# A change to a kernel

A Trainium2 kernel in Tile. Each change is traced through the code before it is run; then its result is given, and at the end why.

## The inputs

From the reference program:

~~~python
D_MODEL = 1024
BATCH = 1
SEQ = 256
DEPTH = 1
DEC_BATCH = 1
DEC_SEQ = 256
PAST_LEN = 128
HEAD_DIM = 64
N_HEADS_A = 8
N_KV_A = 2
WIN_A = 128
DILATED_GROUPS = ((128, 1), (512, 4), (2048, 16))
HB_PER_GROUP = 4
N_HEADS_B = HB_PER_GROUP * len(DILATED_GROUPS)
N_HEADS_M = 4
HEAD_DIM_M = 128
N_MEM = 256
D_FF = 4 * D_MODEL
NUM_BUCKETS = 32
MAX_DIST = 1024
N_BIAS_HEADS = N_HEADS_A + N_HEADS_B
EPS = 1e-6
NEG = -1e30
W_A = N_HEADS_A * HEAD_DIM
W_KV_A = N_KV_A * HEAD_DIM
W_B = N_HEADS_B * HEAD_DIM
W_B_OUT = HB_PER_GROUP * HEAD_DIM
W_M = N_HEADS_M * HEAD_DIM_M
IN_SPLITS = (W_A, W_KV_A, W_KV_A, W_B, W_B, W_B, W_M, D_MODEL, D_MODEL, D_MODEL)
N_IN = sum(IN_SPLITS)
kernel_name = "hybrid_gated_local_dilated_memory_encoder"
_drawn_inputs = setup_inputs
def setup_inputs(seed: int = 0) -> dict:
    key = jax.random.key(seed)
    ks = jax.random.split(key, 20)
    f32 = jnp.float32
    def dense(k, shape):
        return jax.random.normal(k, shape, f32) * (shape[-2] ** -0.5)
    def gain(k, shape):
        return 1.0 + 0.1 * jax.random.normal(k, shape, f32)
    return {
        "x_prompt": jax.random.normal(ks[0], (BATCH, SEQ, D_MODEL), f32),
        "x_sample": jax.random.normal(ks[1], (DEC_BATCH, DEC_SEQ, D_MODEL), f32),
        "mem_prompt": jax.random.normal(ks[2], (BATCH, N_MEM, D_MODEL), f32),
        "mem_sample": jax.random.normal(ks[3], (DEC_BATCH, N_MEM, D_MODEL), f32),
        "rel_bias": 0.5 * jax.random.normal(ks[4], (NUM_BUCKETS, N_BIAS_HEADS), f32),
        "norm1_g": gain(ks[5], (DEPTH, D_MODEL)),
        "w_in": dense(ks[6], (DEPTH, D_MODEL, N_IN)),
        "mem_norm_g": gain(ks[7], (DEPTH, D_MODEL)),
        "w_mem_kv": dense(ks[8], (DEPTH, D_MODEL, 2 * W_M)),
        "sink_logit": 0.5 * jax.random.normal(ks[9], (DEPTH, N_HEADS_A), f32),
        "w_branch_a": dense(ks[10], (DEPTH, W_A, D_MODEL)),
        "w_branch_b": dense(ks[11], (DEPTH, W_B_OUT, D_MODEL)),
        "w_branch_m": dense(ks[12], (DEPTH, W_M, D_MODEL)),
        "w_out": dense(ks[13], (DEPTH, D_MODEL, D_MODEL)),
        "norm2_g": gain(ks[14], (DEPTH, D_MODEL)),
        "w_up": dense(ks[15], (DEPTH, D_MODEL, D_FF)),
        "w_down": dense(ks[16], (DEPTH, D_FF, D_MODEL)),
        "final_norm_g": gain(ks[17], (D_MODEL,)),
    }
def setup_inputs(seed=0):
    import zlib
    import numpy as np
    out = dict(_drawn_inputs(seed))
    spreads = {}
    factors = {'mem_norm_g': 6.249, 'sink_logit': 42.251, 'rel_bias': 3.676}
    for name, (base, spread) in spreads.items():
        noise = np.random.default_rng([zlib.crc32(name.encode()), seed]).standard_normal(out[name].shape)
        drawn = base * np.exp(spread * noise) if base else spread * noise
        out[name] = __import__('jax').numpy.asarray(drawn.astype(out[name].dtype))
    for name, factor in factors.items():
        out[name] = (out[name] * factor).astype(out[name].dtype)
    return out
~~~

## The kernel

This version passes the check below.

~~~python
import math
from contextlib import ExitStack
import numpy as np
import concourse.bass as bass
import concourse.tile as tile
from concourse import mybir
from concourse._compat import with_exitstack
F32 = mybir.dt.float32
F32R = mybir.dt.float32r
AF = mybir.ActivationFunctionType
ALU = mybir.AluOpType
AX = mybir.AxisListType
P = 128
D = 1024
KD = D // P
T = 512
NT = T // P
S = 256
EPS = 1e-6
NEG = -1e30
DIL = 4
NH_A, NH_B = 8, 4
NPH = 2 * DIL - 1
PH = 128
HD, HD_M = 64, 128
def _t5_bucket(rel):
    half = 16
    ret = (rel > 0).astype(np.int32) * half
    n = np.abs(rel)
    max_exact = half // 2
    large = max_exact + (np.log(np.maximum(n, 1) / max_exact) / np.log(1024 / max_exact)
                         * (half - max_exact)).astype(np.int32)
    large = np.minimum(large, half - 1)
    return (ret + np.where(n < max_exact, n, large)).astype(np.int32)
def _constants():
    n = np.arange(PH) - 63
    off = DIL * n[None, :] + np.arange(NPH)[:, None] - (DIL - 1)
    oh = np.zeros((36, NPH, PH), np.float32)
    b = _t5_bucket(off)
    for i in range(32):
        oh[i] = b == i
    oh[32] = np.abs(off) > 128
    oh[33] = np.abs(off) > 64
    oh[34] = 0.0
    oh[35] = off % 16 != 0
    neg = np.zeros((4, 20), np.float32)
    for kind, (h0, n) in enumerate(((0, 8), (8, 4), (12, 4), (16, 4))):
        neg[kind, h0:h0 + n] = NEG
    return oh, neg
class InOrder:
    def __init__(self, tc, engine):
        self.tc, self.engine = tc, engine
    def __getattr__(self, name):
        method = getattr(self.engine, name)
        def call(*args, **kw):
            return self.tc.keep_in_program_order(method(*args, **kw))
        return call
@with_exitstack
def encoder_kernel(ctx: ExitStack, tc: tile.TileContext, a: dict, out: bass.AP):
    nc = tc.nc
    V, A, E = (InOrder(tc, e) for e in (nc.vector, nc.scalar, nc.tensor))
    G, SP = nc.gpsimd, nc.sync
    sb = ctx.enter_context(tc.tile_pool(name="sb", bufs=1))
    ps = ctx.enter_context(tc.tile_pool(name="ps", bufs=8, space=bass.MemoryType.PSUM))
    dr = ctx.enter_context(tc.tile_pool(name="dr", bufs=1, space=bass.MemoryType.DRAM))
    stages = ExitStack()
    at = [stages.enter_context(tc.tile_pool(name="at", bufs=1))]
    ctx.callback(stages.close)
    cnt = [0]
    def nm(s):
        cnt[0] += 1
        return f"{s}{cnt[0]}"
    def s4(s="s"):
        return sb.tile([P, 2, T], F32R, tag="s4", name=nm(s), bufs=21)
    def h2(s="h", dt=F32):
        return sb.tile([P, T], dt, tag="h2", name=nm(s), bufs=20)
    def bank(s="ps"):
        return ps.tile([P, 512], F32, tag="ps", name=nm(s))
    def const(s, shape, dt=F32):
        return sb.tile(shape, dt, name=s, tag=s, bufs=1)
    def small(s, n, bufs=6):
        return sb.tile([P, n], F32, tag=s, name=nm(s), bufs=bufs)
    def f(x):
        return x.bitcast(F32)
    def wide(s):
        return at[0].tile([P, 512], F32, tag="bias", name=nm(s), bufs=3, padded_shape=[P, 768])
    PHS = ((0, 4), (4, NPH))
    oh = [wide("oh") for _ in PHS]
    ones = const("ones", [P, P])
    V.memset(ones, 1.0)
    gains = const("gains", [P, 3, KD])
    SP.dma_start(gains, a["gains"])
    ident = const("ident", [P, P])
    tab = const("tab", [36, 20])
    sink = const("sink", [P, NH_A])
    mhalf = const("mhalf", [P, NT])
    V.memset(mhalf, -0.5)
    def load_consts():
        SP.dma_start(ident, a["ident"])
        SP.dma_start(tab[0:32], a["rel_bias"])
        SP.dma_start(tab[32:36], a["neg"])
        SP.dma_start(sink, bass.AP(tensor=a["sink"].tensor, offset=a["sink"].offset, ap=[[0, P], [1, NH_A]]))
        for (f0, f1), o in zip(PHS, oh):
            SP.dma_start(o[0:36, :(f1 - f0) * PH], a["onehot"][:, f0 * PH:f1 * PH])
    p = bank("warm")
    for i in range(12):
        E.matmul(p[:, :P], ones, ones, start=True, stop=True)
    units = []
    def unit(fn, *srcs):
        units.append((fn, srcs))
    def raw_tile():
        return sb.tile([P, 1024], F32, tag="raw", name=nm("raw"), bufs=2)
    def w_tile():
        return sb.tile([P, 1024], F32R, tag="w", name=nm("w"), bufs=10)
    sub = [V]
    def halves(raw, hi, lo, c):
        A.activation(hi[:, c], raw[:, c], AF.Copy)
        sub[0].tensor_tensor(lo[:, c], raw[:, c], f(hi[:, c]), op=ALU.subtract)
    def chunk(src, n=1024):
        raw, hi, lo = raw_tile(), w_tile(), w_tile()
        SP.dma_start(raw[:, :n], src)
        halves(raw, hi, lo, slice(0, n))
        return hi, lo
    ahead = [1]
    def run():
        need = [(i, s) for i, (_, srcs) in enumerate(units) for s in srcs]
        got, at = [[] for _ in units], 0
        done = 0
        for i, (fn, srcs) in enumerate(units):
            done += len(srcs)
            for fetch in (True, False):
                while at < min(len(need), done + (0 if fetch else ahead[0])):
                    u, s = need[at]
                    got[u].append(s[0]() if callable(s[0]) else chunk(*s))
                    at += 1
                if fetch:
                    fn(*got[i])
    def mm3(o, wh, wl, xh, xl, first, last, more=False):
        E.matmul(o, wh, xh, start=first, stop=False, skip_group_check=more)
        E.matmul(o, wh, xl, start=False, stop=False, skip_group_check=more)
        E.matmul(o, wl, xh, start=False, stop=last, skip_group_check=more)
    def fm(w, X, o):
        n = len(X)
        for k in range(n):
            c = slice(k * P, (k + 1) * P)
            mm3(o, w[0][:, c], w[1][:, c], X[k][:, 0], X[k][:, 1], k == 0, k == n - 1)
    def tm(X, srcs, n, after):
        kk = KD // len(srcs)
        banks = []
        def step(w, i, ts=range(NT)):
            if i == 0:
                banks.extend(bank() for _ in range(NT))
            for t in ts:
                for j in range(kk):
                    k = i * kk + j
                    c = slice(t * P, (t + 1) * P)
                    wc = slice(j * n, (j + 1) * n)
                    mm3(banks[t][:, :n], X[k][:, 0, c], X[k][:, 1, c], w[0][:, wc], w[1][:, wc],
                        k == 0, k == KD - 1)
                if i == len(srcs) - 1:
                    after(t, banks[t][:, :n])
        return [(lambda w, ts=range(NT), i=i: step(w, i, ts), (src, kk * n)) for i, src in enumerate(srcs)]
    def two(src, hi, lo, scale=None):
        A.activation(hi, src, AF.Copy, scale=1.0 if scale is None else scale)
        if scale is None:
            V.tensor_tensor(lo, src, f(hi), op=ALU.subtract)
        else:
            V.scalar_tensor_tensor(lo, src, scale, f(hi), op0=ALU.mult, op1=ALU.subtract)
    def square(accs, r, k, keep=False):
        q = h2("sq") if keep else r
        A.activation(q, r, AF.Square)
        if k < 2:
            accs.append(q)
        else:
            (G, V)[k % 2].tensor_tensor(accs[k % 2], accs[k % 2], q, op=ALU.add)
    def rstd_of(accs, name):
        p = bank()
        for t in range(NT):
            for i in range(2):
                E.matmul(p[:, t:t + 1], accs[i][:, t * P:(t + 1) * P], ones[:, 0:1], start=(i == 0), stop=(i == 1))
        ms = const(name + "ms", [P, NT])
        V.tensor_scalar(ms, p[:, :NT], 1.0 / D, EPS, op0=ALU.mult, op1=ALU.add)
        rp = const(name + "rp", [P, NT])
        G.tensor_tensor(rp, ms, mhalf, op=ALU.pow)
        dg = h2(name + "d")
        V.tensor_tensor(dg.rearrange("p (t c) -> p t c", c=P),
                        ident.unsqueeze(1).to_broadcast([P, NT, P]),
                        rp.unsqueeze(2).to_broadcast([P, NT, P]), op=ALU.mult)
        return rp, dg
    def rows_of(dg):
        p = bank()
        E.matmul(p, ones, dg, start=True, stop=True)
        rf = h2("rf")
        A.activation(rf, p, AF.Copy)
        return rf
    XM, RM, RX, X = [], [], [], []
    MK, MV, mr, pk, xs = [], [], [], [], []
    later = []
    def mem_load(*ks):
        for k in ks:
            r = h2("mr")
            SP.dma_start(r, a["memT"][:, k])
            RM.append(r)
    def mem_split(*ks):
        for k in ks:
            x = s4("m")
            A.activation(x[:, 0], RM[k], AF.Copy, scale=gains[:, 1, k:k + 1])
            V.scalar_tensor_tensor(x[:, 1], RM[k], gains[:, 1, k:k + 1], f(x[:, 0]), op0=ALU.mult,
                                   op1=ALU.subtract)
            XM.append(x)
    def mem_k(w, i, j):
        k = 2 * i + j
        if k == 0:
            pk.extend(bank() for _ in range(4))
        x = XM[k]
        if k == 0:
            for n, (i, xi) in enumerate(((0, 0), (1, 0), (0, 1))):
                for h in range(4):
                    E.matmul(pk[h], w[i][:, h * P:(h + 1) * P], x[:, xi], start=(n == 0), stop=False)
            return
        for h in range(4):
            c = slice(j * 512 + h * P, j * 512 + (h + 1) * P)
            mm3(pk[h], w[0][:, c], w[1][:, c], x[:, 0], x[:, 1], k == 0, k == KD - 1)
    def x_load(*ks):
        for k in ks:
            r = h2("xr")
            SP.dma_start(r, a["xT"][:, k])
            RX.append(r)
    def mem_start():
        msq = []
        ws = [(raw_tile() if i < 2 else sb.tile([P, 1024], F32, tag="s4", name=nm("raw"), bufs=21),
               w_tile(), w_tile()) for i in range(3)]
        two = (slice(0, 512), slice(512, 1024))
        both = slice(0, 1024)
        def w_load(i, cs=(both,)):
            for c in cs:
                (SP if i else A).dma_start(ws[i][0][:, c], a["w_mem"][i][:, c])
        w_load(0, two)
        mem_load(0, 1, 2, 3)
        w_load(1)
        mem_load(4, 5)
        w_load(2)
        mem_load(6, 7)
        load_consts()
        x_load(0, 1, 2, 3)
        for k in range(2):
            halves(*ws[0], two[k])
            mem_split(k)
            mem_k(ws[0][1:], 0, k)
        mem_split(2, 3)
        halves(*ws[1], both)
        ws.append((raw_tile(), w_tile(), w_tile()))
        w_load(3)
        x_load(4, 5, 6, 7)
        mem_k(ws[1][1:], 1, 0)
        mem_k(ws[1][1:], 1, 1)
        mem_split(4, 5)
        halves(*ws[2], both)
        for k in range(4):
            square(msq, RM[k], k)
        mem_k(ws[2][1:], 2, 0)
        mem_k(ws[2][1:], 2, 1)
        mem_split(6, 7)
        for k in range(4, KD):
            square(msq, RM[k], k)
        halves(*ws[3], both)
        mem_k(ws[3][1:], 3, 0)
        rp, dg = rstd_of(msq, "m")
        return ws[3], rp, dg
    def mem_last(w, rp, dg):
        mem_k(w[1:], 3, 1)
        mr.extend((rp, rows_of(dg)))
    st = []
    unit(lambda: st.extend(mem_start()))
    unit(lambda: mem_last(*st))
    def mem_keys():
        for h in range(4):
            m = h2("mk")
            V.tensor_tensor(m, pk[h], mr[1], op=ALU.mult)
            MK.append(m)
    def mem_keys_split():
        for h in range(4):
            x = s4("mk")
            two(MK[h], x[:, 0], x[:, 1])
            MK[h] = x
    unit(mem_keys)
    def mem_v(t, p):
        m = s4("mv")
        two(p, m[:, 0], m[:, 1], mr[0][:, t:t + 1])
        MV.append(m)
    vu = tm(XM, [a["w_mem"][4 + i] for i in range(4)], 512, lambda t, p: later.append(lambda: mem_v(t, p)))
    def x_rows():
        xs.append(rows_of(xs[2][1]))
    def x_split(*ks):
        for k in ks:
            if k < KD:
                r = RX[k]
                V.scalar_tensor_tensor(r, r, gains[:, 0, k:k + 1], xs[3], op0=ALU.mult, op1=ALU.mult)
            if k:
                r, x = RX[k - 1], s4("x")
                A.activation(x[:, 0], r, AF.Copy)
                V.tensor_tensor(x[:, 1], r, f(x[:, 0]), op=ALU.subtract)
                X.append(x)
    def x_squares():
        for k in range(KD):
            square(xs, RX[k], k, True)
    unit(x_squares)
    unit(*vu[0])
    scr = dr.tile([20, NPH, PH], F32, name="scr")
    def tables():
        for (f0, f1), o in zip(PHS, oh):
            w = (f1 - f0) * PH
            p = bank()
            E.matmul(p[0:20, :w], tab, o[0:36, :w], start=True, stop=True)
            ts = wide("tb")
            V.tensor_copy(ts[0:20, :w], p[0:20, :w])
            tbs.append(ts)
    tbs = []
    def spread():
        for (f0, f1), ts in zip(PHS, tbs):
            for ph in range(f0, f1):
                n = 20 if ph == NPH // 2 else 12
                c = slice((ph - f0) * PH, (ph - f0 + 1) * PH)
                G.dma_start(scr[0:n, ph], ts[0:n, c])
    unit(tables)
    unit(lambda: xs.append(rstd_of(xs, "x")))
    held = []
    unit(lambda w: (held.append(w), vu[1][0](w, (0, 1))), vu[1][1])
    unit(spread)
    unit(x_rows)
    unit(lambda: x_split(0, 1))
    unit(lambda: vu[1][0](held[0], (2, 3)))
    unit(lambda: x_split(2, 3, 4))
    unit(lambda: ahead.__setitem__(0, 2))
    unit(*vu[2])
    unit(lambda: x_split(5, 6, 7, 8))
    unit(*vu[3])
    def bias_rows(dst, h, hstep, nh, ph, nph):
        src = bass.AP(tensor=scr.tensor, offset=scr.offset + (h * NPH + ph) * PH,
                      ap=[[1, 64], [hstep * NPH * PH, nh], [PH, nph], [1, 64]])
        SP.dma_start(dst.rearrange("p h (r j) -> p h r j", j=64), src)
    def sm_tile():
        return at[0].tile([P, 2, 384], F32, tag="sp", name=nm("sp"), bufs=3)
    def bias_tile():
        return at[0].tile([P, 2, 384], F32, tag="bias", name=nm("bias"), bufs=3)
    biases = []
    def fetch_bias(h, dilated):
        bt = bias_tile()
        for rq in range(4):
            i, rl = divmod(rq, 2)
            ro = slice(rl * 64, (rl + 1) * 64)
            bias_rows(bt[ro, i:i + 1, :S], 8 * dilated + h, 1, 1, 3 - rq, 4)
            if dilated:
                bias_rows(bt[ro, i:i + 1, S:].rearrange("p i (g k) -> p (i g) k", g=2), 12 + h, 4, 2, 3, 1)
        biases.append(bt)
    def exps(s, src, w, st, scale=1.0):
        for i in range(2):
            A.activation(s[:, i, :w], src(i), AF.Exp, bias=st[:, i:i + 1], scale=scale,
                         accum_out=st[:, 2 + i:3 + i])
    def norm(s, w, st):
        V.reciprocal(st[:, 6:8], st[:, 2:4])
        G.tensor_tensor(s[:, :, :w], s[:, :, :w], st[:, 6:8].unsqueeze(2).to_broadcast([P, 2, w]), op=ALU.mult)
    def turn(s, k0, n):
        b = bank("tp")
        for k in range(n):
            for i in range(2):
                E.transpose(b[:, (2 * k + i) * P:(2 * k + i + 1) * P], s[:, i, (k0 + k) * P:(k0 + k + 1) * P],
                            ident)
        return b
    OM, OA, OB = [None] * 4, [None] * 4, [None] * 2
    q_m, q_a, k_a, VA, VB, V12, QB = {}, {}, {}, [], [], {}, {}
    HALF = (slice(0, 64), slice(64, 128))
    def att_m(h, b):
        r = {}
        def s0():
            q = q_m[h]
            p = bank("sc").rearrange("p (i k) -> p i k", i=2)
            for i in range(2):
                c, k = slice(b * S + i * P, b * S + (i + 1) * P), slice(b * S, (b + 1) * S)
                mm3(p[:, i], q[:, 0, c], q[:, 1, c], MK[h][:, 0, k], MK[h][:, 1, k], True, True)
            s, st = sm_tile(), small("st", 8)
            sc = HD_M ** -0.5
            V.tensor_reduce(st[:, 4:6], p, axis=AX.X, op=ALU.max)
            V.tensor_scalar(st[:, 0:2], st[:, 4:6], -sc, None, op0=ALU.mult)
            exps(s, lambda i: p[:, i], S, st, sc)
            r["s"], r["norm"] = s, lambda: norm(s, S, st)
        def s1():
            r["t"] = turn_two(r["s"])
        def s2():
            o = bank("o")
            for k in range(2):
                v, c, t = MV[2 * b + k], slice(h * P, (h + 1) * P), r["t"][:, :, k * S:(k + 1) * S]
                mm3(o[:, :S], v[:, 0, c], v[:, 1, c], t[:, 0], t[:, 1], k == 0, k == 1)
            if b == 0:
                OM[h] = s4("om")
            c = slice(b * S, (b + 1) * S)
            two(o[:, :S], OM[h][:, 0, c], OM[h][:, 1, c])
        return s0, lambda: r["norm"](), s1, s2
    def by64(x):
        return x.rearrange("p (r j) -> p r j", j=64)
    def turned(x):
        x = by64(x)
        return bass.AP(tensor=x.tensor, offset=x.offset + 63, ap=[*x.ap[:-1], [-1, 64]])
    def split_q(p, scale):
        QQ = s4("qq")
        for e in range(2):
            A.activation(by64(QQ[HALF[e], e]), turned(p[HALF[e]]), AF.Copy, scale=scale)
        for e in range(2):
            u, l = HALF[e], HALF[1 - e]
            V.scalar_tensor_tensor(by64(QQ[l, e]), turned(p[u]), scale, by64(f(QQ[u, e])), op0=ALU.mult,
                                   op1=ALU.subtract)
        return QQ
    def split_k(p):
        KK, KL = s4("kk"), s4("kl")
        for e in range(2):
            for d in range(2):
                A.activation(KK[HALF[d], e], p[HALF[e]], AF.Copy)
        for e in range(2):
            for d in range(2):
                V.tensor_tensor(KL[HALF[d], e], p[HALF[e]], f(KK[HALF[d], e]), op=ALU.subtract)
        return KK, KL
    def scores(o, QQ, KKL, e, b, i):
        c = slice(b * S + i * P, b * S + (i + 1) * P)
        k = slice(b * S, (b + 1) * S)
        for n, K in enumerate(KKL):
            E.matmul(o, QQ[:, e, c], K[:, e, k], start=(n == 0), stop=(n == 1))
    def turn_two(s):
        t = at[0].tile([P, 2, 512], F32R, tag="pT", name=nm("pT"), bufs=2)
        two(turn(s, 0, 2), t[:, 0], t[:, 1])
        return t
    def values(o, v, t, k, last):
        for n in range(2):
            E.matmul(o, v[k], t[:, n, k * S:(k + 1) * S], start=(k == n == 0), stop=last and n == 1)
    def head_out(o, r, O, e, b):
        if b == 0:
            r["sum"] = h2("sum")
        x = h2("lo")
        A.activation(x[HALF[0], :S], o[HALF[1], :S], AF.Copy)
        V.tensor_tensor(turned(r["sum"][HALF[e], b * S:(b + 1) * S]), by64(o[HALF[0], :S]), by64(x[HALF[0], :S]),
                        op=ALU.add)
        if b:
            h = r["sum"][HALF[e]]
            G.tensor_copy(O[HALF[e], 0], h)
            G.tensor_tensor(O[HALF[e], 1], h, f(O[HALF[e], 0]), op=ALU.subtract)
    def att_a(j, e):
        both = {}
        h = j + 4 * e
        def one(b):
            r = {}
            def s0():
                if b == 0:
                    both["bias"] = biases.pop(0)
                p = bank("sc").rearrange("p (i k) -> p i k", i=2)
                s, st = sm_tile(), small("st", 8)
                for i in range(2):
                    scores(p[:, i], q_a[j], k_a[0], e, b, i)
                for i in range(2):
                    V.tensor_tensor_reduce(s[:, i, :S], p[:, i], both["bias"][:, i, :S], scale=1.0,
                                           scalar=sink[:, h:h + 1], op0=ALU.add, op1=ALU.max,
                                           accum_out=st[:, 4 + i:5 + i])
                V.tensor_scalar(st[:, 0:2], st[:, 4:6], -1.0, None, op0=ALU.mult)
                exps(s, lambda i: s[:, i, :S], S, st)
                A.activation(st[:, 4:6], st[:, 0:2], AF.Exp, bias=sink[:, h:h + 1])
                V.tensor_tensor(st[:, 2:4], st[:, 2:4], st[:, 4:6], op=ALU.add)
                r["s"], r["norm"] = s, lambda: norm(s, S, st)
            def s1():
                r["t"] = turn_two(r["s"])
            def s2():
                o = bank("o")
                for k in range(2):
                    values(o[:, :S], [VA[2 * b + i][:, e] for i in range(2)], r["t"], k, k == 1)
                if OA[j] is None:
                    OA[j] = s4("oa")
                head_out(o, both, OA[j], e, b)
            return s0, lambda: r["norm"](), s1, s2
        return [one(b) for b in range(2)]
    def att_b(j, e):
        both = {}
        h = 2 * j + e
        pr = HALF[e]
        def one(b):
            r = {}
            def s0():
                if b == 0:
                    both["bias"] = biases.pop(0)
                s, st = sm_tile(), small("st", 8)
                for i in range(2):
                    p = bank("sc")
                    scores(p[:, :S], QB[j, 0, 0], QB[j, 0, 1], e, b, i)
                    for rl in range(2):
                        c = slice(b * S + i * P + rl * 64, b * S + i * P + rl * 64 + 64)
                        for g in range(2):
                            E.matmul(p[HALF[rl], S + g * 64:S + (g + 1) * 64],
                                     QB[j, 1 + g, 0][pr, c], QB[j, 1 + g, 1][pr, c], start=True, stop=True)
                    V.tensor_tensor_reduce(s[:, i], p[:, :384], both["bias"][:, i], scale=1.0, scalar=NEG,
                                           op0=ALU.add, op1=ALU.max, accum_out=st[:, 4 + i:5 + i])
                V.tensor_scalar(st[:, 0:2], st[:, 4:6], -1.0, None, op0=ALU.mult)
                exps(s, lambda i: s[:, i], 384, st)
                r["s"], r["norm"] = s, lambda: norm(s, 384, st)
            def s1():
                r["t"] = turn_two(r["s"])
                r["t2"] = h2("pT")
                V.tensor_copy(r["t2"][:, :S], turn(r["s"], 2, 1)[:, :S])
            def s2():
                o = bank("o")
                v = [VB[2 * b + k][:, h] for k in range(2)]
                values(o[:, :S], v, r["t"], 0, False)
                for rk in range(4):
                    c = slice(rk * 64, (rk + 1) * 64)
                    E.matmul(o[HALF[0], c], V12[b, rk][:, h * 64:(h + 1) * 64], r["t2"][:, c], start=False,
                             stop=False)
                values(o[:, :S], v, r["t"], 1, True)
                if OB[j] is None:
                    OB[j] = s4("ob")
                head_out(o, both, OB[j], e, b)
            return s0, lambda: r["norm"](), s1, s2
        return [one(b) for b in range(2)]
    def flush(n=2):
        for fn in later[:n]:
            fn()
        del later[:n]
    def proj(src, use):
        def go(w):
            p = bank()
            fm(w, X, p)
            later.append(lambda: use(p))
        return go, (src,)
    QS = HD ** -0.5
    def put(d, k, scale=1.0, query=False):
        def use(p):
            d[k] = h2("q")
            A.activation(by64(d[k]), turned(p) if query else by64(p), AF.Copy, scale=scale)
        return use
    def put_split(d, k, how, *args):
        return lambda p: d.__setitem__(k, how(p, *args))
    def split_m(p):
        x = s4("qm")
        two(p, x[:, 0], x[:, 1])
        return x
    P_m = [proj(a["w_qm"][h], put_split(q_m, h, split_m)) for h in range(4)]
    P_a = [proj(a["w_a"][j], put_split(q_a, j, split_q, QS)) for j in range(4)]
    P_ka = proj(a["w_a"][4], put_split(k_a, 0, split_k))
    P_b = []
    for j in range(2):
        P_b += [proj(a["w_b"][6 * j], put_split(QB, (j, 0, 0), split_q, QS)),
                proj(a["w_b"][6 * j + 1], put_split(QB, (j, 0, 1), split_k))]
        P_b += [proj(a["w_b"][6 * j + 2 * g + n], put(QB, (j, g, n), 1.0 if n else QS, not n))
                for g in (1, 2) for n in range(2)]
    GM = {}
    P_gm = [proj(a["w_g"][ff, 2], put(GM, ff)) for ff in range(KD)]
    def put_v1(t, p):
        if t % 2 == 0:
            va = h2("va", F32R)
            VA.extend(va.rearrange("p (t e n) -> p t e n", t=2, e=2)[:, i] for i in range(2))
        vb = h2("vb", F32R).rearrange("p (h n) -> p h n", h=4)
        VB.append(vb)
        for v, src, n in ((VA[t], p[:, :P], 2), (vb, p[:, P:384], 4)):
            two(src.rearrange("p (h n) -> p h n", h=n), v[:, :, :64], v[:, :, 64:])
    def put_v12(t, p):
        b, i = divmod(t, 2)
        for rl in range(2):
            v = at[0].tile([P, S], F32, tag="v12", name=nm("v12"), bufs=8)
            A.activation(v[HALF[0]], p[HALF[rl], :S], AF.Copy)
            V.tensor_copy(v[HALF[1]], p[HALF[rl], S:])
            V12[b, 2 * i + rl] = v
    def delayed(put):
        return lambda t, p: later.append(lambda: put(t, p))
    P_v1 = tm(X, [a["w_v1"][i] for i in range(4)], 384, delayed(put_v1))
    P_v2 = tm(X, [a["w_v2"][i] for i in range(4)], 512, delayed(put_v12))
    att = ([att_m(h, b) for h in range(4) for b in range(2)]
           + [u for j in range(4) for e in range(2) for u in att_a(j, e)]
           + [u for j in range(2) for e in range(2) for u in att_b(j, e)])
    fill = (P_m[1:2] + [P_ka] + P_m[2:3] + P_a[0:1] + P_m[3:4] + P_v1
            + P_a[1:2] + P_v2 + P_a[2:3] + P_b[0:3] + P_a[3:4] + P_b[3:9]
            + P_b[9:12] + P_gm)
    wanted = [(j + 4 * e, 0) for j in range(4) for e in range(2)] + [(h, 1) for h in range(4)]
    unit(lambda: flush(9))
    unit(mem_keys_split)
    unit(lambda: ahead.__setitem__(0, 3))
    unit(lambda: sub.__setitem__(0, G))
    unit(*P_m[0])
    unit(flush)
    unit(*fill.pop(0))
    for n in range(len(att) + 3):
        if n % 2 == 0 and n >= 4 and wanted:
            unit(lambda hd=wanted.pop(0): fetch_bias(*hd))
        for stage, lag in ((3, 3), (1, 1), (2, 2), (0, 0)):
            if 0 <= n - lag < len(att):
                unit(att[n - lag][stage])
        unit(flush)
        if fill:
            unit(*fill.pop(0))
    unit(lambda: flush(9))
    unit(lambda: sub.__setitem__(0, V))
    while fill:
        unit(*fill.pop(0))
        unit(flush)
    MG, wb, sg = [], [], {}
    def gate(w, ff, br):
        p = bank()
        fm(w, X, p)
        g = h2("g")
        A.activation(g, p, AF.Sigmoid)
        sg[ff, br] = g
    def branches(w, *more):
        ff = len(MG)
        if more:
            wb[:] = more
        A.activation(GM[ff], GM[ff], AF.Sigmoid)
        sg[ff, 2] = GM[ff]
        c0 = (ff % 4) * 256
        parts = ((w[0][:, :512], w[1][:, :512], OA), (wb[0][0][:, c0:c0 + 256], wb[0][1][:, c0:c0 + 256], OB),
                 (w[0][:, 512:], w[1][:, 512:], OM))
        for br, (wh, wl, O) in enumerate(parts):
            p = bank()
            fm((wh, wl), O, p)
            V.tensor_tensor(sg[ff, br], p, sg[ff, br], op=ALU.mult)
        eng = V if ff == KD - 1 else G
        eng.tensor_tensor(sg[ff, 0], sg[ff, 0], sg[ff, 1], op=ALU.add)
        eng.tensor_tensor(sg[ff, 0], sg[ff, 0], sg[ff, 2], op=ALU.add)
        MG.append(sg[ff, 0])
    M = []
    def merge(*ks):
        for k in ks:
            x = s4("mg")
            A.activation(x[:, 0], MG[k], AF.Copy)
            (V, G)[k % 2 if k < KD - 1 else 0].tensor_tensor(x[:, 1], MG[k], f(x[:, 0]), op=ALU.subtract)
            M.append(x)
    for ff in range(KD):
        for br in range(2):
            unit(lambda w, ff=ff, br=br: gate(w, ff, br), (a["w_g"][ff, br],))
        if ff == KD - 1:
            unit(lambda: merge(*range(KD - 1)))
        unit(branches, (a["w_bam"][ff],), *([(a["w_bb"][ff // 4],)] if ff % 4 == 0 else []))
    unit(lambda: merge(KD - 1))
    X1, H = [], []
    def out_proj(w):
        ff = len(H)
        r = h2("xr")
        A.dma_start(r, a["xT"][:, ff])
        p = bank()
        fm(w, M, p)
        V.tensor_tensor(r, p, r, op=ALU.add)
        X1.append(r)
        x = s4("h")
        A.activation(x[:, 0], r, AF.Copy, scale=gains[:, 2, ff:ff + 1])
        V.scalar_tensor_tensor(x[:, 1], r, gains[:, 2, ff:ff + 1], f(x[:, 0]), op0=ALU.mult,
                               op1=ALU.subtract)
        H.append(x)
    for ff in range(KD):
        unit(out_proj, (a["w_o"][ff],))
    NC = 8
    ss = const("ss", [P, NT, 2])
    rr = const("rr", [P, NT])
    nr = const("nr", [P, NT])
    fs = const("fs", [P, NT, 2])
    fr = const("fr", [P, NT])
    x1d = dr.tile([NT, P, D], F32, name="x1d")
    def mlp_pool():
        stages.close()
        at[0] = stages.enter_context(tc.tile_pool(name="ml", bufs=1))
    def block_tile():
        return at[0].tile([P, 1024], F32, tag="blk", name=nm("blk"), bufs=8)
    def turn_x1(t, hh):
        b = bank("tp")
        for i in range(4):
            E.transpose(b[:, i * P:(i + 1) * P], X1[4 * hh + i][:, t * P:(t + 1) * P], ident)
        x = h2("xt")
        A.activation(x, b, AF.Copy)
        A.activation(h2("junk"), b, AF.Square, accum_out=ss[:, t, hh:hh + 1])
        A.dma_start(x1d[t, :, hh * 512:(hh + 1) * 512], x)
    def inv_ms():
        V.tensor_tensor(rr, ss[:, :, 0], ss[:, :, 1], op=ALU.add)
        V.tensor_scalar(rr, rr, 1.0 / D, EPS, op0=ALU.mult, op1=ALU.add)
        V.reciprocal(rr, rr)
        V.tensor_scalar(nr, rr, -1.0, None, op0=ALU.mult)
    UP, blocks = {}, {}
    def up(w, ff):
        c, m = divmod(ff, 4)
        if m % 2 == 0:
            UP[c, m // 2] = sb.tile([P, 2, T], F32, tag="s4", name=nm("u"), bufs=21)
        p = bank()
        fm(w, H, p)
        flush(9)
        r = h2("r")
        A.activation(r, p, AF.Relu)
        A.activation(UP[c, m // 2][:, m % 2], r, AF.Square)
    def block(c, n):
        k, h = ((0, 0), (0, 1), (1, 0), (1, 1))[("11", "12", "21", "22").index(n)]
        return a["w_dn"][c // 2, h, 2 * (c % 2) + k]
    def load_blocks(c):
        if c in blocks:
            return
        t = {n: block_tile() for n in "T2BC"}
        for n, b in (("T", "11"), ("2", "21"), ("C", "12"), ("B", "22")):
            SP.dma_start(t[n], block(c, b))
        G.dma_start(t["C"], block(c, "22"), accum_op=ALU.add)
        blocks[c] = t
    def parts(c, n):
        def go():
            load_blocks(c)
            hi, lo = w_tile(), w_tile()
            src = blocks[c][n[0]]
            A.activation(hi, src, AF.Copy)
            V.tensor_tensor(lo, src, f(hi), op=ALU.subtract)
            if n[1:]:
                G.dma_start(src, block(c, n[1:]), accum_op=ALU.add)
            return hi, lo
        return go
    forms = {}
    def form(c, name):
        lo, hi = UP[c, 0], UP[c, 1]
        A11, A21, A12, A22 = lo[:, :, :S], lo[:, :, S:], hi[:, :, :S], hi[:, :, S:]
        def less(u, v):
            d = h2("f").rearrange("p (j t) -> p j t", j=2)
            V.tensor_tensor(d, u, v, op=ALU.subtract)
            return d
        if name in ("P1", "P2", "Q4"):
            src = {"P1": A11, "P2": A12, "Q4": A22}[name]
        elif name == "Q5":
            src = forms[c, "S1"] = less(A21, A22)
        elif name == "Q6":
            src = forms[c, "S2"] = less(A11, forms.pop((c, "S1")))
        elif name == "P7":
            src = less(A11, A21)
        else:
            src = less(A12, forms.pop((c, "S2")))
        x = s4("f")
        xh, xl = (x[:, i].rearrange("p (j t) -> p j t", j=2) for i in range(2))
        A.activation(xh, src, AF.Copy)
        V.tensor_tensor(xl, src, f(xh), op=ALU.subtract)
        forms[c, name] = x
    acc, banks = {}, {}
    def add_to(k, i, p, op=ALU.add):
        if (k, i) in acc:
            V.tensor_tensor(acc[k, i], acc[k, i], p, op=op)
        else:
            acc[k, i] = h2("acc")
            A.activation(acc[k, i], p, AF.Copy, scale=1.0 if op == ALU.add else -1.0)
    PRODUCTS = dict(P1=("T12", "a", "V", -1), P2=("2", "a", "11", 1), Q5=("T22", "d", "G", 1),
                    Q6=("T21", "c", "V", 1), P7=("C", "e", "G", -1), Q3=("B", "d", "12", 1), Q4=("T", "e", "21", 1))
    def product(w, c, name):
        _, bk, to, sign = PRODUCTS[name]
        x = forms.pop((c, name))
        new = name in ("P1", "Q5", "Q6", "P7")
        for i in range(2):
            if new:
                banks[bk, i] = bank()
            p = banks[bk, i]
            for j in range(2):
                t = slice(j * S + i * P, j * S + (i + 1) * P)
                k = slice(j * 512, (j + 1) * 512)
                mm3(p, x[:, 0, t], x[:, 1, t], w[0][:, k], w[1][:, k], new and j == 0, j == 1, not new)
        flush(9)
        ps_ = [banks[bk, i] for i in range(2)]
        if c < NC - 1:
            later.append(lambda: [add_to(to, i, ps_[i], ALU.add if sign > 0 else ALU.subtract) for i in range(2)])
        else:
            later.append(lambda: last_sums(name, ps_))
    xt, gf = {}, []
    def fetch_x1():
        for t in range(NT):
            xt[t] = sb.tile([P, 2, 512], F32, tag="s4", name=nm("xt"), bufs=21)
            SP.dma_start(xt[t], x1d[t].rearrange("p (h n) -> p h n", h=2))
        g = sb.tile([P, 2, 512], F32, tag="s4", name=nm("gf"), bufs=21)
        SP.dma_start(g, bass.AP(tensor=a["gf"].tensor, offset=a["gf"].offset, ap=[[0, P], [T, 2], [1, T]]))
        gf.append(g)
    def scaled(y, t, hh, src, sign=1):
        V.scalar_tensor_tensor(y, src, (rr if sign > 0 else nr)[:, t:t + 1], y, op0=ALU.mult, op1=ALU.add)
    def last_sums(name, ps_):
        for i in range(2):
            p, lo, hi = ps_[i], i, i + 2
            y = {(t, hh): xt[t][:, hh] for t in (lo, hi) for hh in range(2)}
            if name == "P1":
                add_to("V", i, p, ALU.subtract)
            elif name == "Q5":
                add_to("G", i, p)
                scaled(y[lo, 0], lo, 0, acc["11", i])
            elif name == "P2":
                finish(lo, 0, y[lo, 0], p)
            elif name == "Q6":
                add_to("V", i, p)
                for k in ("12", "G"):
                    V.tensor_tensor(acc[k, i], acc[k, i], acc["V", i], op=ALU.add)
                V.tensor_tensor(acc["21", i], acc["21", i], acc["V", i], op=ALU.subtract)
                scaled(y[lo, 1], lo, 1, acc["12", i])
                scaled(y[hi, 1], hi, 1, acc["G", i])
                scaled(y[hi, 0], hi, 0, acc["21", i])
            elif name == "P7":
                finish(hi, 1, y[hi, 1], p, -1)
            elif name == "Q3":
                finish(lo, 1, y[lo, 1], p)
                final(lo)
            else:
                finish(hi, 0, y[hi, 0], p)
                final(hi)
    def finish(t, hh, y, p, sign=1):
        scaled(y, t, hh, p, sign)
        A.activation(h2("junk"), y, AF.Square, accum_out=fs[:, t, hh:hh + 1])
        V.tensor_tensor(y, y, gf[0][:, hh], op=ALU.mult)
    def final(t):
        r = fr[:, t:t + 1]
        V.tensor_tensor(r, fs[:, t, 0:1], fs[:, t, 1:2], op=ALU.add)
        V.tensor_scalar(r, r, 1.0 / D, EPS, op0=ALU.mult, op1=ALU.add)
        G.tensor_tensor(r, r, mhalf[:, 0:1], op=ALU.pow)
        A.activation(xt[t][:, 0], xt[t][:, 0], AF.Copy, scale=r)
        V.tensor_scalar(xt[t][:, 1], xt[t][:, 1], r, None, op0=ALU.mult)
        for hh in range(2):
            (A, SP)[hh].dma_start(out[t * P:(t + 1) * P, hh * 512:(hh + 1) * 512], xt[t][:, hh])
    unit(mlp_pool)
    ORDER = ("P1", "P2", "Q5", "Q6", "P7", "Q3", "Q4")
    LAST = ("P1", "Q5", "P2", "Q6", "P7", "Q3", "Q4")
    def down(c, n):
        name = (ORDER if c < NC - 1 else LAST)[n]
        unit(lambda w: product(w, c, name), (parts(c, PRODUCTS[name][0]),))
    def make(c, n):
        unit(lambda: form(c, (ORDER if c < NC - 1 else LAST)[n]))
    for c in range(NC):
        for m in range(4):
            if c:
                down(c - 1, m)
                make(c - 1, m + 3)
            unit(lambda w, ff=4 * c + m: up(w, ff), (a["w_up"][4 * c + m],))
            if c == 0:
                unit(lambda m=m: turn_x1(m, 0))
                unit(lambda m=m: turn_x1(m, 1))
            if m == 0:
                unit(lambda c=c: load_blocks(c))
        if c == 0:
            unit(inv_ms)
            unit(lambda: ahead.__setitem__(0, 3))
        for n in range(3):
            if c:
                down(c - 1, 4 + n)
            make(c, n)
    unit(fetch_x1)
    for n in range(7):
        down(NC - 1, n)
        if n < 4:
            make(NC - 1, n + 3)
    unit(lambda: flush(9))
    run()
def _tokens(x):
    return x.reshape(S // DIL, DIL, D).transpose(1, 0, 2).reshape(S, D)
def _cols(w, n):
    return w.reshape(KD, P, n, P).transpose(2, 1, 0, 3).reshape(n, P, KD * P)
def _rows(w):
    return w.reshape(4, 2, P, -1).transpose(0, 2, 1, 3).reshape(4, P, -1)
def _layout(i):
    w = i["w_in"][0]
    at = np.cumsum([0, 512, 128, 128, 768, 768, 768, 512, 1024, 1024, 1024])
    qa, ka, va, qb, kb, vb, qm, ga, gb, gm = (w[:, at[n]:at[n + 1]] for n in range(10))
    o = {}
    x = np.concatenate([_tokens(i["x_prompt"]), _tokens(i["x_sample"])])
    o["xT"] = x.T.reshape(KD, P, T).transpose(1, 0, 2)
    m = np.concatenate([i["mem_prompt"][0], i["mem_sample"][0]])
    o["memT"] = m.T.reshape(KD, P, T).transpose(1, 0, 2)
    o["gains"] = np.stack([i["norm1_g"][0], i["mem_norm_g"][0], i["norm2_g"][0]]).reshape(3, KD, P).transpose(2, 0, 1)
    o["gf"] = i["final_norm_g"].reshape(1, D)
    o["sink"] = i["sink_logit"].reshape(1, NH_A)
    o["rel_bias"] = i["rel_bias"]
    o["ident"] = np.eye(P, dtype=np.float32)
    oh, neg = _constants()
    o["onehot"] = oh.reshape(36, NPH * PH)
    o["neg"] = neg
    wm = i["w_mem_kv"][0]
    o["w_mem"] = np.concatenate([_rows(wm[:, :512]), _rows(wm[:, 512:])])
    o["w_qm"] = _cols(qm, 4)
    qap = qa.reshape(D, 2, 4, 64).transpose(0, 2, 1, 3).reshape(D, 512)
    o["w_a"] = _cols(np.concatenate([qap, ka], 1), 5)
    o["w_v1"] = _rows(np.concatenate([va, vb[:, :256]], 1))
    o["w_v2"] = _rows(vb[:, 256:])
    tiles = []
    for j in range(2):
        for g in range(3):
            c = slice(g * 256 + j * P, g * 256 + (j + 1) * P)
            tiles += [qb[:, c], kb[:, c]]
    o["w_b"] = _cols(np.concatenate(tiles, 1), 12)
    o["w_g"] = np.stack([_cols(g, 8) for g in (ga, gb, gm)], 1)
    wa = i["w_branch_a"][0].reshape(2, 4, 64, D).transpose(1, 0, 2, 3).reshape(4, P, 8, P)
    wm = i["w_branch_m"][0].reshape(4, P, 8, P)
    o["w_bam"] = np.concatenate([wa, wm]).transpose(2, 1, 0, 3).reshape(8, P, 8 * P)
    o["w_bb"] = i["w_branch_b"][0].reshape(2, P, 2, 4, P).transpose(2, 1, 3, 0, 4).reshape(2, P, 8 * P)
    o["w_o"] = _cols(i["w_out"][0], 8)
    o["w_up"] = _cols(i["w_up"][0], 32)
    o["w_dn"] = i["w_down"][0].reshape(4, 4, 2, P, 2, 512).transpose(0, 4, 1, 3, 2, 5).reshape(4, 2, 4, P, 1024)
    return {k: np.ascontiguousarray(v) for k, v in o.items()}
def kernel(**inputs):
    import concourse.bacc as bacc
    from concourse.bass_utils import run_bass_kernel_spmd
    nc = bacc.Bacc("TRN2", target_bir_lowering=False, num_devices=1)
    arrays, args = {}, {}
    for name, v in _layout({k: np.asarray(v) for k, v in inputs.items()}).items():
        arrays["in_" + name] = v
        args[name] = nc.dram_tensor("in_" + name, v.shape, mybir.dt.from_np(v.dtype), kind="ExternalInput").ap()
    out = nc.dram_tensor("out", (T, D), F32, kind="ExternalOutput").ap()
    with tile.TileContext(nc) as tc:
        encoder_kernel(tc, args, out)
    r = run_bass_kernel_spmd(nc, [arrays], core_ids=[0])
    y = np.asarray(r.results[0]["out"]).reshape(2, DIL, S // DIL, D).transpose(0, 2, 1, 3).reshape(2, 1, S, D)
    return np.ascontiguousarray(y[0]), np.ascontiguousarray(y[1])
~~~

## The check

Each version is built for the chip and then run in the instruction-level simulator with its race detector on. The run must end, and the outputs must be finite and agree with the reference within bounds. A version can fail by a data race, a semaphore race, a deadlock, NaN or inf, wrong values, a read of memory that it has not written, or a refusal by the build. The simulator fills memory that was never written with NaN and refuses most reads of bytes that still belong to an earlier tile. Tile gives a tile its slot at its first write; tiles of one tag take their slots in the order in which the code first writes them, while other ready work may be reordered; a deadlock over slots is found when the kernel is built. The race detector takes semaphore waits and drains, with what follows from them, as order. Queue order serves between TensorE's matmuls and transposes, except in the row-tile case below; on another engine it does not order a compute instruction's write after an earlier compute instruction's read, whatever the distance. It also counts as data races, when nothing orders them, two engines on one PSUM bank and 32-partition quadrant, reads included; two matmuls from different row tiles of one tiling mode into one bank and quadrant; and two Pool instructions in which different Q7 cores both read or both write the same 16 partitions, the cores being counted from each operand's start partition. A wait on an engine's compute instruction covers its earlier compute instructions. Most reads of SBUF or PSUM bytes last written under another tensor's name are refused, padding included.

## Change 1, to the kernel above

~~~diff
--- before.py
+++ after.py
@@ -122,6 +122,11 @@
         halves(raw, hi, lo, slice(0, n))
         return hi, lo
     ahead = [1]
+    lows = []
+    def lower(keep=0):
+        for fn in lows[:len(lows) - keep]:
+            fn()
+        del lows[:len(lows) - keep]
     def run():
         need = [(i, s) for i, (_, srcs) in enumerate(units) for s in srcs]
         got, at = [[] for _ in units], 0
@@ -134,6 +139,7 @@
                     got[u].append(s[0]() if callable(s[0]) else chunk(*s))
                     at += 1
                 if fetch:
+                    lower()
                     fn(*got[i])
     def mm3(o, wh, wl, xh, xl, first, last, more=False):
         E.matmul(o, wh, xh, start=first, stop=False, skip_group_check=more)
@@ -652,8 +658,7 @@
     NC = 8
     ss = const("ss", [P, NT, 2])
     rr = const("rr", [P, NT])
-    nr = const("nr", [P, NT])
-    fs = const("fs", [P, NT, 2])
+    fs = const("fs", [P, NT, 3])
     fr = const("fr", [P, NT])
     x1d = dr.tile([NT, P, D], F32, name="x1d")
     def mlp_pool():
@@ -673,18 +678,31 @@
         V.tensor_tensor(rr, ss[:, :, 0], ss[:, :, 1], op=ALU.add)
         V.tensor_scalar(rr, rr, 1.0 / D, EPS, op0=ALU.mult, op1=ALU.add)
         V.reciprocal(rr, rr)
-        V.tensor_scalar(nr, rr, -1.0, None, op0=ALU.mult)
     UP, blocks = {}, {}
-    def up(w, ff):
+    up_bank = {}
+    def up(w, ff, half):
+        if half == 0:
+            up_bank[ff] = w, bank()
+        w, p = up_bank[ff]
+        for k in range(4 * half, 4 * half + 4):
+            c = slice(k * P, (k + 1) * P)
+            mm3(p, w[0][:, c], w[1][:, c], H[k][:, 0], H[k][:, 1], k == 0, k == KD - 1)
+        flush(9)
+        if half:
+            later.append(lambda: put_up(ff, p))
+    def put_up(ff, p):
         c, m = divmod(ff, 4)
         if m % 2 == 0:
             UP[c, m // 2] = sb.tile([P, 2, T], F32, tag="s4", name=nm("u"), bufs=21)
-        p = bank()
-        fm(w, H, p)
-        flush(9)
-        r = h2("r")
+        r, u = h2("r"), UP[c, m // 2][:, m % 2]
         A.activation(r, p, AF.Relu)
-        A.activation(UP[c, m // 2][:, m % 2], r, AF.Square)
+        A.activation(u, r, AF.Square)
+        if c == NC - 1:
+            x = s4("f")
+            A.activation(x[:, 0], u, AF.Copy)
+            lows.append(lambda: V.tensor_tensor(x[:, 1], u, f(x[:, 0]), op=ALU.subtract))
+            LAST.append(x)
+    LAST = []
     def block(c, n):
         k, h = ((0, 0), (0, 1), (1, 0), (1, 1))[("11", "12", "21", "22").index(n)]
         return a["w_dn"][c // 2, h, 2 * (c % 2) + k]
@@ -702,9 +720,11 @@
             hi, lo = w_tile(), w_tile()
             src = blocks[c][n[0]]
             A.activation(hi, src, AF.Copy)
-            V.tensor_tensor(lo, src, f(hi), op=ALU.subtract)
-            if n[1:]:
-                G.dma_start(src, block(c, n[1:]), accum_op=ALU.add)
+            def low():
+                V.tensor_tensor(lo, src, f(hi), op=ALU.subtract)
+                if n[1:]:
+                    G.dma_start(src, block(c, n[1:]), accum_op=ALU.add)
+            lows.append(low)
             return hi, lo
         return go
     forms = {}
@@ -728,7 +748,7 @@
         x = s4("f")
         xh, xl = (x[:, i].rearrange("p (j t) -> p j t", j=2) for i in range(2))
         A.activation(xh, src, AF.Copy)
-        V.tensor_tensor(xl, src, f(xh), op=ALU.subtract)
+        lows.append(lambda: V.tensor_tensor(xl, src, f(xh), op=ALU.subtract))
         forms[c, name] = x
     acc, banks = {}, {}
     def add_to(k, i, p, op=ALU.add):
@@ -753,10 +773,7 @@
                 mm3(p, x[:, 0, t], x[:, 1, t], w[0][:, k], w[1][:, k], new and j == 0, j == 1, not new)
         flush(9)
         ps_ = [banks[bk, i] for i in range(2)]
-        if c < NC - 1:
-            later.append(lambda: [add_to(to, i, ps_[i], ALU.add if sign > 0 else ALU.subtract) for i in range(2)])
-        else:
-            later.append(lambda: last_sums(name, ps_))
+        later.append(lambda: [add_to(to, i, ps_[i], ALU.add if sign > 0 else ALU.subtract) for i in range(2)])
     xt, gf = {}, []
     def fetch_x1():
         for t in range(NT):
@@ -765,42 +782,39 @@
         g = sb.tile([P, 2, 512], F32, tag="s4", name=nm("gf"), bufs=21)
         SP.dma_start(g, bass.AP(tensor=a["gf"].tensor, offset=a["gf"].offset, ap=[[0, P], [T, 2], [1, T]]))
         gf.append(g)
-    def scaled(y, t, hh, src, sign=1):
-        V.scalar_tensor_tensor(y, src, (rr if sign > 0 else nr)[:, t:t + 1], y, op0=ALU.mult, op1=ALU.add)
-    def last_sums(name, ps_):
-        for i in range(2):
-            p, lo, hi = ps_[i], i, i + 2
-            y = {(t, hh): xt[t][:, hh] for t in (lo, hi) for hh in range(2)}
-            if name == "P1":
-                add_to("V", i, p, ALU.subtract)
-            elif name == "Q5":
-                add_to("G", i, p)
-                scaled(y[lo, 0], lo, 0, acc["11", i])
-            elif name == "P2":
-                finish(lo, 0, y[lo, 0], p)
-            elif name == "Q6":
-                add_to("V", i, p)
-                for k in ("12", "G"):
-                    V.tensor_tensor(acc[k, i], acc[k, i], acc["V", i], op=ALU.add)
-                V.tensor_tensor(acc["21", i], acc["21", i], acc["V", i], op=ALU.subtract)
-                scaled(y[lo, 1], lo, 1, acc["12", i])
-                scaled(y[hi, 1], hi, 1, acc["G", i])
-                scaled(y[hi, 0], hi, 0, acc["21", i])
-            elif name == "P7":
-                finish(hi, 1, y[hi, 1], p, -1)
-            elif name == "Q3":
-                finish(lo, 1, y[lo, 1], p)
-                final(lo)
-            else:
-                finish(hi, 0, y[hi, 0], p)
-                final(hi)
-    def finish(t, hh, y, p, sign=1):
-        scaled(y, t, hh, p, sign)
-        A.activation(h2("junk"), y, AF.Square, accum_out=fs[:, t, hh:hh + 1])
-        V.tensor_tensor(y, y, gf[0][:, hh], op=ALU.mult)
-    def final(t):
+    def scaled(y, t, src):
+        V.scalar_tensor_tensor(y, src, rr[:, t:t + 1], y, op0=ALU.mult, op1=ALU.add)
+    def combine(t):
+        i = t % 2
+        for hh, k in enumerate(("11", "12") if t < 2 else ("21", "G")):
+            if k != "11":
+                V.tensor_tensor(acc[k, i], acc[k, i], acc["V", i], op=ALU.subtract if k == "21" else ALU.add)
+            scaled(xt[t][:, hh], t, acc[k, i])
+    def last_down(t, *ws):
+        c = slice(t * P, (t + 1) * P)
+        flush(9)
+        lower()
+        later.append(lambda: combine(t))
+        for hh in range(2):
+            cols = ((0, 256), (256, 512)) if t == NT - 1 and hh else ((0, 512),)
+            for part, (n0, n1) in enumerate(cols):
+                p = bank()[:, :n1 - n0]
+                for k in range(4):
+                    x, w = LAST[k], ws[2 * (k // 2) + hh]
+                    n = slice((k % 2) * 512 + n0, (k % 2) * 512 + n1)
+                    mm3(p, x[:, 0, c], x[:, 1, c], w[0][:, n], w[1][:, n], k == 0, k == 3)
+                later.append(lambda hh=hh, p=p, n0=n0, n1=n1, part=part: finish(t, hh, p, n0, n1, hh + part))
+        later.append(lambda: final(t, 2 + (t == NT - 1)))
+        if t == NT - 1:
+            flush(9)
+    def finish(t, hh, p, n0, n1, at_):
+        y = xt[t][:, hh, n0:n1]
+        scaled(y, t, p)
+        A.activation(h2("junk")[:, n0:n1], y, AF.Square, accum_out=fs[:, t, at_:at_ + 1])
+        V.tensor_tensor(y, y, gf[0][:, hh, n0:n1], op=ALU.mult)
+    def final(t, n):
         r = fr[:, t:t + 1]
-        V.tensor_tensor(r, fs[:, t, 0:1], fs[:, t, 1:2], op=ALU.add)
+        V.tensor_reduce(r, fs[:, t, :n], axis=AX.X, op=ALU.add)
         V.tensor_scalar(r, r, 1.0 / D, EPS, op0=ALU.mult, op1=ALU.add)
         G.tensor_tensor(r, r, mhalf[:, 0:1], op=ALU.pow)
         A.activation(xt[t][:, 0], xt[t][:, 0], AF.Copy, scale=r)
@@ -809,36 +823,31 @@
             (A, SP)[hh].dma_start(out[t * P:(t + 1) * P, hh * 512:(hh + 1) * 512], xt[t][:, hh])
     unit(mlp_pool)
     ORDER = ("P1", "P2", "Q5", "Q6", "P7", "Q3", "Q4")
-    LAST = ("P1", "Q5", "P2", "Q6", "P7", "Q3", "Q4")
-    def down(c, n):
-        name = (ORDER if c < NC - 1 else LAST)[n]
-        unit(lambda w: product(w, c, name), (parts(c, PRODUCTS[name][0]),))
     def make(c, n):
-        unit(lambda: form(c, (ORDER if c < NC - 1 else LAST)[n]))
+        unit(lambda: form(c, ORDER[n]))
     for c in range(NC):
-        for m in range(4):
-            if c:
-                down(c - 1, m)
-                make(c - 1, m + 3)
-            unit(lambda w, ff=4 * c + m: up(w, ff), (a["w_up"][4 * c + m],))
+        for h in range(8):
+            ff, half = 4 * c + h // 2, h % 2
+            unit(lambda *w, ff=ff, half=half: up(w[0] if w else None, ff, half), *([(a["w_up"][ff],)] if half == 0 else []))
             if c == 0:
-                unit(lambda m=m: turn_x1(m, 0))
-                unit(lambda m=m: turn_x1(m, 1))
-            if m == 0:
+                unit(lambda h=h: turn_x1(h % 4, h // 4))
+            if h == 1 and c < NC - 1:
                 unit(lambda c=c: load_blocks(c))
+            if c and h < 7:
+                for n in ((1, 2) if h == 0 else (h + 2,)):
+                    if n < 7:
+                        make(c - 1, n)
+                unit(lambda w, c=c - 1, n=ORDER[h]: product(w, c, n), (parts(c - 1, PRODUCTS[ORDER[h]][0]),))
         if c == 0:
             unit(inv_ms)
             unit(lambda: ahead.__setitem__(0, 3))
-        for n in range(3):
-            if c:
-                down(c - 1, 4 + n)
-            make(c, n)
+        if c < NC - 1:
+            make(c, 0)
     unit(fetch_x1)
-    for n in range(7):
-        down(NC - 1, n)
-        if n < 4:
-            make(NC - 1, n + 3)
-    unit(lambda: flush(9))
+    kept = []
+    unit(lambda *w: (kept.extend(w), last_down(0, *w)), *[(block(NC - 1, n),) for n in ("11", "12", "21", "22")])
+    for t in range(1, NT):
+        unit(lambda t=t: last_down(t, *kept))
     run()
 def _tokens(x):
     return x.reshape(S // DIL, DIL, D).transpose(1, 0, 2).reshape(S, D)
~~~

### Trace

1. Hunks in order.
 - `lows`/`lower` are new, and `run` calls `lower()` just before every `fn(*got[i])`.
 - `nr` is dropped and `fs` goes from [P,4,2] to [P,4,3]. That removes 16 bytes and adds 16 bytes per partition.
 - `up` is split into two halves sharing one "ps" bank. `put_up` is queued on `later`, and for c = 7 it makes s4 tiles kept in `LAST`.
 - `parts` and `form` defer the low part, and `parts` also defers the accumulating DMA.
 - `product` always queues `add_to`.
 - `last_sums` gives way to `combine`, `last_down`, `finish` and `final`.
 - The unit order is rewritten. The last four weight blocks become plain `chunk`s under tags "raw" and "w".

2. Is a low part always written before it is read? `form` appends the write of `xl`, and the next unit, whatever it is, starts with `lower()`. `parts` runs in the prefetch after some `fn`, and the next unit's `lower()` writes `lo` before its matmuls. The consuming product is itself a later unit, so both operands are written in trace order. The low functions capture locals of their own call (`x`, `src`, `hi`, `lo`), so no loop variable goes stale. None of them appends to `lows`, so nothing is lost by the `del`.

3. The deferred accumulate: T is read for "T12", then gets block 12 added, then is read for "T22", and so on. Could the next T fetch be traced before the previous `low`? With `ahead` at 3 and one source per consuming unit, each unit's trailing loop fetches one pair, and a `lower()` lies between two such loops. P2 ("2") also stands between P1 and Q5. The order read hi, read lo, add, next read is kept, and Tile tracks it on the block tile.

4. `up` by hand for ff = 0. Half 0 stores `(w, bank())` and runs k = 0..3 with start at k = 0. Half 1 runs k = 4..7 with stop at k = 7. Matmuls in between go to other banks. The PSUM page of the Trainium skill says a starting matmul clears bits only in its own bank, so the open sum survives. The unit without a source gets `None`, replaced by `w, p = up_bank[ff]`.

5. `put_up` against `form`. At the end of loop c, `make(c, 0)` looks up both `UP[c, 0]` and `UP[c, 1]`. `put_up(4c+2)` is queued at h = 5 and flushed at latest by `up` at h = 6, so the key exists. P1 reads only `lo`, whose m = 0 and 1 are done. `put_up(4c+3)` is flushed at h = 0 of loop c+1, before `make(c, 1)`, which reads `hi`. Closed.

6. Product order in loop c: h = 0..6 give P1, P2, Q5, Q6, P7, Q3, Q4. Forms: n = 0 before the loop, 1 and 2 at h = 0, then 3, 4, 5, 6 at h = 1..4. Each is ready, and S1 and S2 are popped in the old order. P2 accumulates onto P1's bank "a". Is P1's value read first? `product` queues `add_to("V", ...)`, and `up` at h = 1 calls `flush(9)` before P2 is traced. Likewise Q5 (h = 2) is flushed at h = 3 before Q3 at h = 5, and P7 (h = 4) at h = 5 before Q4 at h = 6.

7. PSUM banks, eight slots. At h = 4 the live ones are d (2), one up bank and e (2), with c (2) already read in trace: seven at most. At h = 0 there are one up bank and a (2), plus the previous loop's last banks already read. Every new bank's first matmul waits only on reads traced earlier, so the in-order engines form no cycle here.

8. "w" slots, ten, five pairs. The up pair now lives across one product. Sequence U0, P1, P2, U1: after P1, pairs U0, P2, U1, Q5 are live, which is four. At the end, after up 31's first half: U3, Q4, B0, B1. After Q4: U3, B0, B1, B2. Half 1 frees U3, and B3 comes at `last_down(0)`. Eight tiles are then held to the end. `lo` is written before the next `hi`, so first-write order equals code order. "raw" needs only two, since `chunk` reads at once.

9. s4 slots, 21. During c = 7: H 8, UP[6] 2, UP[7] 2, up to 4 `LAST`, about 3 forms, giving 19. At `fetch_x1`, five new tiles come when H's and the forms' last reads have all been traced. h2: ten `acc`, a few `less` tiles, `r`, `junk`, below 20; in c = 0, eight X1 plus temporaries. "blk": at h = 1, `load_blocks(c)` needs four beside the four of c-1, and the parts of c-2 were all fetched in the previous loop. Fits.

10. Are all four `LAST` entries there? `put_up(28..30)` flush within loop 7, while `put_up(31)` is queued at h = 7. `last_down(0)` begins with `flush(9)` then `lower()`, so `LAST[3]` and its low half are written before the matmuls. The flush at h = 7 also ran Q4's `add_to` for c = 6, so `acc["21", i]` is complete.

11. Values of the last chunk. `block` gives rows c*512 + k*256 + j*128 + p and columns h*512 + n. `ws` is ordered 11, 12, 21, 22, and `ws[2 * (k // 2) + hh]` with column offset `(k % 2) * 512` is the row block of feature tile k. `LAST[k]` is feature tile 28 + k, tokens `t*P` on. This is the plain product. The old `last_sums` finished C12 as 12+V, C22 as G+V, C21 as 21-V and C11 as 11; `combine` does the same with `i = t % 2`, each key once, V unaltered. Signs agree, and `nr` has no user left.

12. The tail for t = 3: hh = 1 is split into 256 + 256, `at_` takes 0, 1, 2 and n = 3. For t < 3, n = 2, so the unwritten `fs[:, t, 2]` is never read. The queue holds at most five entries against `flush(9)`. Closures: `t` is a parameter, and `hh`, `p`, `n0`, `n1`, `part` are defaults. The `junk` slice is write-only.

13. Operands: `scaled` has one PSUM input and one SBUF tensor with a [P,1] scalar, within the PSUM page's limit of one PSUM tensor input. `tensor_reduce` reads [P,n] in SBUF along the free axis into [P,1]. No GpSimd instruction touches PSUM. The V write to `y` after A's square read is a cross-engine dependence that Tile tracks.

14. `turn_x1(h % 4, h // 4)` covers all eight (t, hh) pairs in loop 0, before `inv_ms` and long before `fetch_x1` reads x1d.

15. Weighing: no fault stands. The riskiest new access is the read of `LAST[3][:, 1]` in `last_down(0)`, closed by its own `flush(9)` followed by `lower()`. Next come the w slots with a held up pair, at four of five pairs. The forecast is a pass, with residual doubt on slot counts.

Verdict before the run: it passes the check (chance of passing: 88 in 100).

### Result

The version passed the check. It also gave the right result on a Trainium2 chip.

## Why change 1 passed

A near version read memory that it had not written, or went out of bounds:

~~~text
RuntimeError: Attempt to read data for sbuf tensor f1247_6822 (id: 958) accessed memory that's potentially conflicting with
  - f1203_6605 (line 74, id: 922)
~~~

From that version to this one:

~~~diff
--- before.py
+++ after.py
@@ -794,4 +794,5 @@
         c = slice(t * P, (t + 1) * P)
         flush(9)
+        lower()
         later.append(lambda: combine(t))
         for hh in range(2):
@@ -844,8 +845,8 @@
             make(c, 0)
     unit(fetch_x1)
-    held = []
-    unit(lambda *w: (held.extend(w), last_down(0, *w)), *[(block(NC - 1, n),) for n in ("11", "12", "21", "22")])
+    kept = []
+    unit(lambda *w: (kept.extend(w), last_down(0, *w)), *[(block(NC - 1, n),) for n in ("11", "12", "21", "22")])
     for t in range(1, NT):
-        unit(lambda t=t: last_down(t, *held))
+        unit(lambda t=t: last_down(t, *kept))
     run()
 def _tokens(x):
~~~

`put_up(31)` is queued by the last `up`, after that unit's own `flush(9)`. The following `fetch_x1` unit does not flush, so the function first runs inside `last_down(0)`. There it appends the write of `x[:, 1]` to `lows`, but `run` has already called `lower()` for this unit. `last_down(0)` then reads `LAST[3]` through `x[:, 1, c]`. The `lower()` placed after `flush(9)` writes that half first.

The near version lacks that call, so the write would be traced only before `last_down(1)`, after `last_down(0)`'s matmuls. Its message fits: `f1247_6822` is an "f" tile, likely `LAST[3]`, whose bytes still belong to `f1203_6605`. The rule, a refused read of bytes left by an earlier tile, comes from the stated check and the message.

The other hunk removes a second fault (not run). An earlier `held` list is used by the `vu[1]` lambdas. Rebinding the name before `run()` makes all of them share one list, so `held.append(w)` puts an old weight pair ahead of the four blocks, and `last_down(t, *held)` for t = 1 to 3 would take it as `ws[0]`. The message names an "f" tile, not a "w" tile. `kept` keeps the lists apart.

The trace in hindsight. The forecast was right. Step 10 decided it, by the order `flush(9)` then `lower()` in `last_down(0)`, and step 15 rightly named `LAST[3][:, 1]` as the riskiest read. Step 13's "`scaled` has one PSUM input" is false for `combine`: there `src` is `acc[k, i]`, an SBUF tile, so that call has no PSUM input; the limit of one still holds. The recounts of seven banks, four live weight pairs and five queued entries agree with the code. Step 9's 19 s4 tiles is only an upper bound: at most three `LAST` tiles exist during the c = 7 loop, because `LAST[3]` is made in `last_down(0)`, after the last read of `H`. The simulator pass settles the step 15 doubt on slot counts for the build. The trace did not check that `kept` is a fresh name beside the earlier `held`; the passing version has no such collision.

To carry over. When writes are deferred through two queues, check that draining one cannot append to the other after its last drain before the read; when lambdas run late, check that a new list does not rebind a name they captured.
